# A change to a kernel

A Trainium2 kernel in raw Bass. Each change is traced through the code before it is run; then its result is given, and at the end why.

## The inputs

From the reference program:

~~~python
D_MODEL = 1024
BATCH = 1
SEQ = 1024
DEPTH = 2
N_MIXERS = 2
N_CONV_LAYERS = (DEPTH + N_MIXERS - 1) // N_MIXERS
N_MLA_LAYERS = DEPTH // N_MIXERS
CONV_WIDTH = 3
N_HEADS = 8
Q_LORA_RANK = 384
KV_LORA_RANK = 256
QK_NOPE_DIM = 128
QK_ROPE_DIM = 64
QK_HEAD_DIM = QK_NOPE_DIM + QK_ROPE_DIM
V_HEAD_DIM = 128
LATENT_DIM = Q_LORA_RANK + KV_LORA_RANK + QK_ROPE_DIM
ROPE_THETA = 10000.0
Q_BLOCK = 128
N_GROUPS = 8
EXPERTS_PER_GROUP = 8
N_EXPERTS = N_GROUPS * EXPERTS_PER_GROUP
TOP_K = 2
D_FF_EXPERT = 384
MOE_BLOCK = 128
RMS_EPS = 1e-6
MAX_POS_OFFSET = 1024
kernel_name = 'hybrid_conv_mla_hier_moe_encoder'
_drawn_inputs = setup_inputs
def setup_inputs(seed: int = 0) -> dict:
    key = jax.random.key(seed)
    ks = iter(jax.random.split(key, 32))
    f32 = jnp.float32
    def w(shape, fan_in):
        return jax.random.normal(next(ks), shape, f32) * (fan_in ** -0.5)
    def gain(shape):
        return 1.0 + 0.02 * jax.random.normal(next(ks), shape, f32)
    x = jax.random.normal(next(ks), (BATCH, SEQ, D_MODEL), f32)
    offsets = jax.random.randint(next(ks), (BATCH, 1), 0, MAX_POS_OFFSET, dtype=jnp.int32)
    positions = offsets + jnp.arange(SEQ, dtype=jnp.int32)[None, :]
    nc, nm, L = N_CONV_LAYERS, N_MLA_LAYERS, DEPTH
    return {
        'x': x,
        'positions': positions,
        'conv_norm_w': gain((nc, D_MODEL)),
        'conv_w_in': w((nc, D_MODEL, 3 * D_MODEL), D_MODEL),
        'conv_k': w((nc, CONV_WIDTH, D_MODEL), CONV_WIDTH),
        'conv_w_out': w((nc, D_MODEL, D_MODEL), D_MODEL),
        'mla_norm_w': gain((nm, D_MODEL)),
        'mla_w_down': w((nm, D_MODEL, LATENT_DIM), D_MODEL),
        'mla_q_lat_norm': gain((nm, Q_LORA_RANK)),
        'mla_kv_lat_norm': gain((nm, KV_LORA_RANK)),
        'mla_w_q_up': w((nm, Q_LORA_RANK, N_HEADS * QK_HEAD_DIM), Q_LORA_RANK),
        'mla_w_kv_up': w((nm, KV_LORA_RANK, N_HEADS * (QK_NOPE_DIM + V_HEAD_DIM)), KV_LORA_RANK),
        'mla_q_head_norm': gain((nm, QK_HEAD_DIM)),
        'mla_k_head_norm': gain((nm, QK_HEAD_DIM)),
        'mla_w_out': w((nm, N_HEADS * V_HEAD_DIM, D_MODEL), N_HEADS * V_HEAD_DIM),
        'ffn_norm_w': gain((L, D_MODEL)),
        'router_w_group': w((L, D_MODEL, N_GROUPS), D_MODEL),
        'router_b_group': 0.01 * jax.random.normal(next(ks), (L, N_GROUPS), f32),
        'router_w_expert': w((L, D_MODEL, N_EXPERTS), D_MODEL),
        'router_b_expert': 0.01 * jax.random.normal(next(ks), (L, N_EXPERTS), f32),
        'exp_w_gate': w((L, N_EXPERTS, D_MODEL, D_FF_EXPERT), D_MODEL),
        'exp_w_up': w((L, N_EXPERTS, D_MODEL, D_FF_EXPERT), D_MODEL),
        'exp_w_down': w((L, N_EXPERTS, D_FF_EXPERT, D_MODEL), D_FF_EXPERT),
    }
def setup_inputs(seed=0):
    import zlib
    import numpy as np
    out = dict(_drawn_inputs(seed))
    spreads = {}
    factors = {'mla_norm_w': 8.0,
     'mla_q_lat_norm': 8.0,
     'mla_kv_lat_norm': 8.0,
     'mla_q_head_norm': 8.0,
     'mla_k_head_norm': 8.0,
     'router_b_group': 5.728,
     'router_b_expert': 4.174}
    for name, (base, spread) in spreads.items():
        noise = np.random.default_rng([zlib.crc32(name.encode()), seed]).standard_normal(out[name].shape)
        drawn = base * np.exp(spread * noise) if base else spread * noise
        out[name] = __import__('jax').numpy.asarray(drawn.astype(out[name].dtype))
    for name, factor in factors.items():
        out[name] = (out[name] * factor).astype(out[name].dtype)
    return out
~~~

## The kernel

This version passes the check below. Parts that the changes do not touch are left out, as marked.

~~~python
from contextlib import ExitStack
import numpy as np
import concourse.bass as bass
from concourse import mybir
F32 = mybir.dt.float32
I32 = mybir.dt.int32
BF16 = mybir.dt.bfloat16
F32R = mybir.dt.float32r
ALU = mybir.AluOpType
ACT = mybir.ActivationFunctionType
X = mybir.AxisListType.X
P = 128
D, S = 1024, 1024
KD = D // P
NT = S // P
# ... lines 16 to 20 left out
KF = FF // P
RANKS = 64
MAXR = 2 * S // RANKS
NH, NOPE, ROPE, VD = 8, 128, 64, 128
QD = NOPE + ROPE
QL, KVL = 384, 256
LAT = QL + KVL + ROPE
# ... lines 28 to 34 stand in the diff
    if isinstance(value, int) and value <= 0:
        return
    eng.wait_ge(sem, value)
class Chain:
    def __init__(self, eng, sem):
        self.eng, self.sem, self.base, self.n = eng, sem, 0, 0
    def at(self, base):
        self.base, self.n = base, 0
    def mark(self, ins):
        ins.then_inc(self.sem, 1)
        self.n += 1
    def sync(self, ins=None):
        if ins is not None:
            self.mark(ins)
        self.eng.wait_ge(self.sem, self.base + self.n)
class Core:
    def __init__(self, nc, ins, out, ctx):
# ... lines 52 to 57 left out
        self.hT = sb("hT", [P, KD, S])
        self.rows_at = -(-nc.sbuf_base // 32) * 32
        assert self.rows_at == self.hT_at + 4 * KD * S
        self.rows = sb("rows", [P, 4, D])
# ... lines 62 to 65 left out
        self.ident = sb("ident", [P, P])
        self.before = sb("before", [P, P], BF16)
# ... lines 68 to 89 left out
        self.arena = sb("arena", [P, self.arena_words])
        self.route_words = 2996
        at = self.arena_words - self.route_words
# ... lines 93 to 104 left out
        self.whole_arena = self.arena[:, :]
# ... lines 106 to 109 left out
        self.ps = ctx.enter_context(nc.psum_tensor("ps", [P, 8, BANK], F32))
        self.h_rows = nc.dram_tensor("h_rows", [S, D], F32, kind="Internal").ap()
        self.y_rows = nc.dram_tensor("y_rows", [2 * S, D], F32, kind="Internal").ap()
    def typed(self, name, at, shape, dt, place=None):
        place = self.arena_at if place is None else place
        t = self.nc.alloc_sbuf_tensor_at(name, shape, dt, offset=place + 4 * at)
        return t[tuple(slice(None) for _ in shape)]
    def carve(self, place=None):
        at = [0]
# ... lines 119 to 132 left out
        piece.at = at
        return piece
def bc(ap, axis, n):
    a = ap.unsqueeze(axis)
    shape = list(a.shape)
    shape[axis] = n
    return a.broadcast_to(shape)
# ... lines 140 to 149 left out
class Norm:
    def __init__(self, c, sems, which, route, banks, logit_bank=None, split=None):
# ... lines 152 to 156 left out
        self.squares = sems("norm_squares")
        self.var_ready = sems("norm_var_ready")
        self.rstd_ready = sems("norm_rstd_ready")
        self.rows_ready = sems("norm_rows_ready")
# ... lines 161 to 168 left out
    def act_squares(self, act, t):
# ... lines 170 to 175 left out
        act.activation(c.rows[:, t % 4, :], c.x[:, t, :], ACT.Square,
                       accum_out=c.sumsq[:, t:t + 1]).then_inc(self.squares, 1)
    def dve_var(self, dve, t):
        c = self.c
        dve.wait_ge(self.squares, t + 1)
# ... lines 181 to 187 left out
    def act_rows(self, act, t):
        c = self.c
        act.wait_ge(self.rstd_ready, t + 1)
        row, xt = c.rows[:, t % 4, :], c.x[:, t, :]
        if self.route:
            row = row.rearrange("p (h m j) -> p m h j", h=2, j=4)
            xt = xt.rearrange("p (m h j) -> p m h j", h=2, j=4)
        act.activation(row, xt, ACT.Copy, scale=c.rstd[:, t:t + 1]).then_inc(self.rows_ready, 1)
# ... lines 196 to 239 left out
    def dve_evacuate_split(self, dve, t):
# ... lines 241 to 247 left out
        for g in range(2):
            dve.wait_ge(self.high_ready, 2 * t + g + 1)
            for j in range(4):
                k = 4 * g + j
                ins = dve.scalar_tensor_tensor(out=self.split[:, 1, k, cols], in0=c.ps[:, self.banks[g], j * P:(j + 1) * P],
# ... lines 253 to 255 left out
    def pe_route(self, pe, t):
        c = self.c
        wait(pe, self.logits_copied, t)
        at = (t % 2) * P
# ... lines 260 to 265 left out
    def act_logits(self, act, t):
# ... lines 267 to 269 left out
        at = (t % 2) * P
        act.activation(c.logits[:, t, :], c.ps[:, self.logit_bank, at:at + NL],
                       ACT.Copy, scale=c.rstd[:, t:t + 1]).then_inc(self.logits_copied, 1)
    def dve_route(self, dve, t):
# ... lines 274 to 276 left out
        ts = slice(t, t + 2)
# ... lines 278 to 320 left out
        for k in range(2):
            at = 2 * (k * NT + t)
# ... lines 323 to 360 left out
class OutProjection:
# ... lines 362 to 460 left out
    def pe_program(self, pe, y_ready):
        c = self.c
        def product(t, h):
            n = 2 * t + h
            wait(pe, self.x_added, n - 3)
            bank = c.ps[:, n % 4, :]
# ... lines 467 to 499 left out
def conv_phase(c, experts, places):
# ... lines 501 to 541 left out
    x_low_ready = sems("x_low_ready")
# ... lines 543 to 552 left out
    with nc.Block() as block:
# ... lines 554 to 644 left out
        def _(act):
# ... lines 646 to 662 left out
            def squares(t):
                wait(act, x_squares, t - 3)
                act.activation(c.rows[:, t % 4, :], c.x[:, t, :], ACT.Square, accum_out=c.sumsq[:, t:t + 1]).then_inc(x_squares, 1)
# ... lines 666 to 698 left out
        def _(dve):
            def low_x(t):
                for g in range(2):
                    dve.wait_ge(x_high_ready, 2 * t + g + 1)
                    for j in range(4):
                        k, cols = 4 * g + j, slice(t * P, (t + 1) * P)
                        last = dve.scalar_tensor_tensor(out=hT_split[:, LOW, k, cols],
                                                        in0=c.ps[:, TURN_BANKS[t][g], j * P:(j + 1) * P],
                                                        scalar=c.norm_w[:, 0, k:k + 1], in1=hT_split[:, HIGH, k, cols],
                                                        op0=ALU.mult, op1=ALU.subtract)
                    last.then_inc(x_low_ready, 1)
            def find_var(t):
                dve.wait_ge(x_squares, t + 1)
                dve.tensor_scalar(c.var[:, t:t + 1], c.sumsq[:, t:t + 1], 1.0 / D, EPS,
                                  ALU.mult, ALU.add).then_inc(x_var_ready, 1)
# ... lines 714 to 760 left out
        def _(pe):
            pe.wait_ge(consts, N_CONST)
            def turn_x(t):
                pe.wait_ge(x_loaded[t], 16)
                for g in range(2):
                    if t >= 4:
                        pe.wait_ge(x_low_ready, 2 * (t - 1 if t > 4 else 0) + g + 1)
                    for j in range(4):
                        k = 4 * g + j
                        last = pe.transpose(c.ps[:, TURN_BANKS[t][g], j * P:(j + 1) * P],
                                            c.x[:, t, k * P:(k + 1) * P], c.ident[:, :])
                    last.then_inc(x_turned, 1)
# ... lines 773 to 781 left out
            def multiply(ct):
                for h in range(HT):
                    n = HT * ct + h
                    wait(pe, z_half, n - 1)
                    wait(pe, gb_scaled, n - 1)
                    if isinstance(n, int) and n < HT:
                        pe.wait_ge(x_low_ready, 2 * NT // HT * (n + 1))
# ... lines 789 to 814 left out
class LatentPlaces:
    LOW_AT, HIGH_AT, RING_AT, EARLY_AT = 7296, 7296 + KD * LAT, 7296 + 2 * KD * LAT, 23680
    def __init__(self, c, sems):
        self.c = c
        self.w_lat = c.arena[:, 0:KD * LAT].rearrange("p (k m) -> p k m", m=LAT)
        self.w_high = c.typed("w_lat_high", self.HIGH_AT, [P, KD, LAT], F32R)
        self.w_low = c.typed("w_lat_low", self.LOW_AT, [P, KD, LAT], F32R)
# ... lines 822 to 829 stand in the diff
        self.qk_gain = c.attn_gain[:, KQ + KKV:]
        self.rope_gain = c.rope_gain
        self.piece_t = piece
# ... lines 833 to 836 left out
        self.y_loaded = [sems(f"y_pair_loaded{i}") for i in range(Y_RING)]
# ... lines 838 to 840 left out
    def load_small(self, sp):
        c, ins, loaded = self.c, self.c.ins, self.small_loaded
        sp.dma_start(c.pos_i[:, :], ins["positions"][0].rearrange("(t p) -> p t", p=P)).then_inc(loaded, 16)
        sp.dma_start(self.lat_gain[:, 0:KQ], ins["mla_q_lat_norm"][0].rearrange("(k p) -> p k", p=P)).then_inc(loaded, 16)
        sp.dma_start(self.lat_gain[:, KQ:KQ + KKV],
                     ins["mla_kv_lat_norm"][0].rearrange("(k p) -> p k", p=P)).then_inc(loaded, 16)
        for i, name in enumerate(("mla_q_head_norm", "mla_k_head_norm")):
            sp.dma_start(self.qk_gain[:, 2 * i:2 * i + 1], ins[name][0, 0:NOPE].rearrange("(p a) -> p a", a=1)).then_inc(loaded, 16)
            sp.dma_start(self.rope_gain[:, i, :], ins[name][0, NOPE:QD].partition_broadcast(P)).then_inc(loaded, 16)
    SMALL = 7
    def load_y(self, sp, t):
        src = self.c.y_rows.rearrange("(k t p) d -> t p k d", k=2, p=P)[t]
        sp.dma_start(self.y_pair[t % Y_RING], src).then_inc(self.y_loaded[t % Y_RING], 16)
# ... lines 854 to 857 left out
    def dve_low(self, dve):
        for k in range(KD):
            dve.wait_ge(self.high_ready, k + 1)
            dve.scalar_tensor_tensor(out=self.w_low[:, k, :], in0=self.w_lat[:, k, :],
                                     scalar=self.c.norm_w[:, 2, k:k + 1], in1=self.w_high[:, k, :],
                                     op0=ALU.mult, op1=ALU.subtract).then_inc(self.low_ready, 1)
def moe_phase(c, layer, experts, places=None):
# ... lines 865 to 867 left out
    last = places is None
# ... lines 869 to 938 left out
    with nc.Block() as block:
# ... lines 940 to 1178 left out
        def _(pe):
# ... lines 1180 to 1206 left out
            def turn_x(g, slot):
                pe.wait_ge(gather_done[slot], g * 8 + (16 - 8 * slot))
                pe.wait_ge(xT_ready, g + free(0))
                rows = gathered[:, slot, :].rearrange("p (m j) -> p j m", j=4)
                for j in range(4):
                    last_ = pe.transpose(c.ps[:, slot, j * P:(j + 1) * P], rows[:, j, :], c.ident[:, :])
                last_.then_inc(x_turned, 1)
# ... lines 1214 to 1224 left out
            def turn_h(g, slot):
                pe.wait_ge(gate_up_copied, g + done(0))
                pe.wait_ge(hidden_ready, g + free(0))
                rows = gate_up[:, slot, :].rearrange("p (m j) -> p j m", j=KF)
# ... lines 1229 to 1267 left out
def attention_phase(c, experts, places):
# ... lines 1269 to 1271 left out
    latT = piece(KQ + KKV, S)
    w_q = piece(2, KQ, QD)
    w_kv = piece(2, KKV, NOPE + VD)
    heads_at = (KQ + KKV) * S + 2 * (KQ * QD + KKV * (NOPE + VD))
    K_SETS = 3
    k_split = c.typed("k_split", heads_at, [P, 2, K_SETS, S], F32R)
# ... lines 1278 to 1289 stand in the diff
    q_k_rows = piece_r(2, 4, P)
    raw = piece_r(2, QD + NOPE + VD)
    junk = (piece_t(QD + NOPE), c.logits[:, :, :].rearrange("p t n -> p (t n)")[:, 0:QD + NOPE])
    rot = piece(4, ROPE)
    head_sumsq = piece_t(2, 2)
    head_sum2 = piece_t(2, 2)
    head_var = piece_t(2, 2)
    head_rstd = piece_t(2, 2)
    k_rope_sumsq = piece_t(NT, 2)
# ... lines 1299 to 1303 left out
    lat_var = piece_t(NT, 3)
    lat_rstd = piece_t(NT, 3)
    eps_var = piece_t(NT, 1)
# ... lines 1307 to 1322 stand in the diff
    w_out_low = c.typed("mla_w_out_low", 2 * KD * D, [P, 2, KD, BANK], F32R)
    y_split = c.typed("mla_y_split", 0, [P, 2, 2, KD, P], F32R)
    probs = c.rows
    oT = c.hT
    HR = ROPE // 2
    SCALE = float(QD) ** -0.5
# ... lines 1329 to 1333 left out
    sin_out = sems("sin_out")
# ... lines 1335 to 1338 left out
    x_low_ready = sems("x_low_ready")
    x_squares = sems("x_squares")
    x_var_ready = sems("x_var_ready")
    lat_products = sems("lat_products")
# ... lines 1343 to 1346 left out
    lat_scaled = sems("lat_scaled")
    lat_turned = sems("lat_turned")
    latT_ready = sems("latT_ready")
    k_rope_ready = sems("k_rope_ready")
    up_products = sems("up_products")
    raw_copied = sems("raw_copied")
    head_squares = sems("head_squares")
# ... lines 1354 to 1357 left out
    rows_ready = sems("rows_ready")
    v_copied = sems("v_copied")
# ... lines 1360 to 1363 left out
    qk_turned = sems("qk_turned")
    qkT_ready = sems("qkT_ready")
# ... lines 1366 to 1381 left out
    freqs = (10000.0 ** (-np.arange(0, ROPE, 2) / ROPE)).astype(np.float32)
    TWO_PI = 2 * np.pi
    PI_A = float(np.float32(6.28125))
    PI_B = float(np.float32(np.round((TWO_PI - PI_A) * 2**22) / 2**22))
    PI_C = float(np.float32(TWO_PI - PI_A - PI_B))
    ROUND = 1.5 * 2.0**23
# ... lines 1388 to 1394 stand in the diff
    with nc.Block() as block:
        @block.sync
        def _(sp):
            def load_head(h, slot):
                w = ins["mla_w_q_up"][0].rearrange("(k p) (h m) -> p k h m", p=P, h=NH)
                sp.dma_start(w_q[:, slot, :, :], w[:, :, bass.ds(h, 1), :].rearrange("p k a m -> p (k a) m")
# ... lines 1401 to 1407 left out
            for t in range(Y_RING, NT):
                sp.wait_ge(x_squares, t - Y_RING + 1)
                places.load_y(sp, t)
            with sp.Fori(1, NH // 2) as pair:
                for slot in range(2):
                    sp.wait_ge(up_products, NT * (2 * pair + slot - 1))
                    load_head(2 * pair + slot, slot)
            sp.wait_ge(up_products, TILES)
            sp.wait_ge(scores, 2 * (TILES - NT))
# ... lines 1417 to 1419 left out
        def _(pool):
            for i in range(HR):
                pool.memset(inv_freq[:, i:i + 1], float(freqs[i])).then_inc(freq_set, 1)
# ... lines 1423 to 1429 stand in the diff
                h, i, slot = p // NT, p % NT, p % 2
                pool.wait_ge(head_var_ready, p + 1)
                pool.tensor_tensor(head_rstd[:, slot, :], head_var[:, slot, :], c.minus_half[:, 0:2],
# ... lines 1433 to 1455 stand in the diff
        def _(act):
            def split_x(t):
                for g in range(2):
                    act.wait_ge(x_turned, 2 * t + g + 1)
                    act.activation(hT_split[:, t % 2, HIGH, 4 * g:4 * g + 4, :],
                                   c.ps[:, X_BANKS[g], :].rearrange("p (a m) -> p a m", m=P), ACT.Copy
                                   ).then_inc(x_high_ready, 1)
            def square_x(t):
                act.wait_ge(x_added, t + 1)
                act.activation(places.y_pair[t % Y_RING][:, 0, :], c.x[:, t, :], ACT.Square,
                               accum_out=c.sumsq[:, t:t + 1]).then_inc(x_squares, 1)
# ... lines 1467 to 1487 stand in the diff
                if t + 1 < NT:
                    split_x(t + 1)
                    square_x(t + 1)
                if t == TRIG_AT:
# ... lines 1492 to 1507 stand in the diff
                wait(act, probs_turned[1], s - 1)
                act.activation(probs[:, slot, :], c.ps[:, 2 * slot:2 * slot + 2, :].rearrange("p a b -> p (a b)"),
                               ACT.Exp, bias=minus_max[:, slot, :], scale=SCALE,
                               accum_out=row_sum[:, slot, :]).then_inc(exps, 1)
# ... lines 1512 to 1515 left out
            def high_probs(s):
                for g, used in enumerate((half_products, pair_products)):
                    act.wait_ge(probs_turned[g], s + 1)
                    wait(act, used, s // 2)
                    act.activation(probsT[:, HIGH, 4 * g:4 * g + 4, (s % 2) * P:(s % 2 + 1) * P],
                                   c.ps[:, PROB_BANKS[g], :].rearrange("p (a m) -> p a m", m=P),
                                   ACT.Copy).then_inc(p_high_ready[g], 1)
            def copy_out(q):
# ... lines 1524 to 1530 stand in the diff
                    exp(s)
                    high_probs(s - 1)
# ... lines 1533 to 1546 left out
        def _(dve):
            trig = Chain(dve, trig_step)
            def angles():
                dve.wait_ge(freq_set, HR + 3)
                dve.wait_ge(places.small_loaded, 16 * places.SMALL)
                trig.sync(dve.tensor_copy(pos_f, c.pos_i[:, :]))
                trig.sync(dve.tensor_tensor(angle, bc(pos_f, 2, HR), bc(inv_freq, 1, NT), ALU.mult))
                trig.sync(dve.tensor_scalar(turns_, angle, 1.0 / TWO_PI, ROUND, ALU.mult, ALU.add))
                trig.sync(dve.tensor_scalar(turns_, turns_, -ROUND, None, ALU.add))
            def reduce_angles():
                for part in (PI_A, PI_B, PI_C):
                    trig.sync(dve.scalar_tensor_tensor(out=angle, in0=turns_, scalar=-part, in1=angle,
                                                       op0=ALU.mult, op1=ALU.add))
            def sine_inputs():
                trig.sync(dve.tensor_scalar(turns_, angle, PI_MAX / 2, -TWO_PI, ALU.is_gt, ALU.mult))
                trig.sync(dve.scalar_tensor_tensor(out=turns_, in0=angle, scalar=TWO_PI / 4, in1=turns_,
                                                   op0=ALU.add, op1=ALU.add))
                dve.tensor_scalar(angle, angle, PI_MAX, -PI_MAX, ALU.min, ALU.max).then_inc(sin_in, 1)
                dve.tensor_scalar(turns_, turns_, PI_MAX, -PI_MAX, ALU.min, ALU.max).then_inc(sin_in, 1)
            def combine(t):
                dve.wait_ge(places.y_loaded[t % Y_RING], 16 * (t // Y_RING + 1))
                for k in range(2):
                    wait(dve, pair_added, t + 1 if k == 1 else 0)
                    dve.scalar_tensor_tensor(out=c.x[:, t, :], in0=places.y_pair[t % Y_RING][:, k, :],
                                             scalar=c.gates[:, k, t:t + 1], in1=c.x[:, t, :], op0=ALU.mult,
                                             op1=ALU.add).then_inc((pair_added, x_added)[k], 1)
            def low_x(t):
                for g in range(2):
                    dve.wait_ge(x_high_ready, 2 * t + g + 1)
                    ks = slice(4 * g, 4 * g + 4)
                    dve.tensor_tensor(hT_split[:, t % 2, LOW, ks, :],
                                      c.ps[:, X_BANKS[g], :].rearrange("p (a m) -> p a m", m=P),
                                      hT_split[:, t % 2, HIGH, ks, :], ALU.subtract).then_inc(x_low_ready, 1)
            def x_var(t):
                dve.wait_ge(x_squares, t + 1)
                dve.tensor_scalar(lat_var[:, t, 2:3], c.sumsq[:, t:t + 1], 1.0 / D, EPS,
                                  ALU.mult, ALU.add).then_inc(x_var_ready, 1)
                dve.tensor_scalar(eps_var[:, t, :], c.sumsq[:, t:t + 1], EPS / D, EPS * EPS,
                                  ALU.mult, ALU.add).then_inc(x_var_ready, 1)
            def find_lat_var(t):
                dve.wait_ge(lat_squares, 2 * t + 2)
                dve.wait_ge(x_var_ready, 2 * t + 2)
                for i, width in enumerate((QL, KVL)):
                    last = dve.scalar_tensor_tensor(out=lat_var[:, t, i:i + 1], in0=lat_sumsq[:, t, i:i + 1],
                                                    scalar=1.0 / width, in1=eps_var[:, t, :], op0=ALU.mult, op1=ALU.add)
# ... lines 1592 to 1622 stand in the diff
                    a, b = half * HR, (half + 1) * HR
                    o = (1 - half) * HR
# ... lines 1625 to 1639 stand in the diff
                wait(dve, head_rstd_ready, p - 1)
                dve.tensor_tensor(head_sum2[:, slot, :], head_sumsq[:, slot, :], k_rope_sumsq[:, p % NT, :],
                                  ALU.add).then_inc(head_step, 1)
                dve.wait_ge(head_step, p + 1)
                dve.tensor_scalar(head_var[:, slot, :], head_sum2[:, slot, :], 1.0 / QD, EPS,
                                  ALU.mult, ALU.add).then_inc(head_var_ready, 1)
# ... lines 1646 to 1660 stand in the diff
                dve.wait_ge(qk_turned, p + 1)
                q_high, k_high = q_split[:, HIGH, :, cols], k_split[:, par, 0:2, cols]
                dve.tensor_copy(q_high, turned[:, 0:2, :]).then_inc(qk_high_ready, 1)
                dve.tensor_tensor(k_high, turned[:, 2:4, :], bc(qk_gain[:, 2:4], 2, P), ALU.mult).then_inc(qk_high_ready, 1)
# ... lines 1665 to 1670 left out
                dve.tensor_tensor(below, turned[ROPE:P, 3, :], below, ALU.subtract).then_inc(qkT_ready, 1)
            def find_max(s):
                slot = s % 2
                for half in range(2):
                    dve.wait_ge(scores, 2 * s + half + 1)
                    dve.tensor_reduce(row_max[:, slot, half:half + 1], c.ps[:, 2 * slot + half, :],
                                      X, ALU.max).then_inc(max_found, 1)
# ... lines 1678 to 1680 left out
            def low_probs(s, g):
                dve.wait_ge(p_high_ready[g], s + 1)
                out = slice((s % 2) * P, (s % 2 + 1) * P)
                dve.tensor_tensor(probsT[:, LOW, 4 * g:4 * g + 4, out],
                                  c.ps[:, PROB_BANKS[g], :].rearrange("p (a m) -> p a m", m=P),
                                  probsT[:, HIGH, 4 * g:4 * g + 4, out], ALU.subtract).then_inc(p_low_ready[g], 1)
            def invert(s):
                dve.wait_ge(exps, s + 1)
# ... lines 1689 to 1701 stand in the diff
                    if s + AHEAD_TURN < TILES:
                        rotate(s + AHEAD_TURN)
                    invert(s)
# ... lines 1705 to 1716 left out
                if s + AHEAD_UP < TILES:
                    find_var(s + AHEAD_UP)
            for g in range(2):
                low_probs(TILES - 1, g)
            dve.wait_ge(router_loaded, 16 * 4)
# ... lines 1722 to 1735 stand in the diff
                for g in range(2):
                    for j in range(4):
                        k = 4 * g + j
                        last = pe.transpose(c.ps[:, X_BANKS[g], j * P:(j + 1) * P],
                                            c.x[:, t, k * P:(k + 1) * P], c.ident[:, :])
                    last.then_inc(x_turned, 1)
            def latents(t, part):
                m0, m1 = ((0, QL), (QL, LAT))[part]
                bank = 2 * (t % 2) + part
                for k in range(KD):
                    if part == 0 and k % 4 == 0:
                        pe.wait_ge(x_low_ready, 2 * t + k // 4 + 1)
                    for a, b in PARTS:
                        w = (w_lat_high, w_lat_low)[b]
# ... lines 1750 to 1783 stand in the diff
                q = slice(s % NT * P, (s % NT + 1) * P)
                for half in range(2):
                    if s % NT == 0:
                        pe.wait_ge(qkT_ready, s + 4 * (half + 1))
                    keys = slice(half * BANK, (half + 1) * BANK)
# ... lines 1789 to 1795 left out
            def turn_probs(s, turned):
                pe.wait_ge(probs_ready, s + 1)
                pe.wait_ge(qkT_ready, turned)
                for g in range(2):
                    wait(pe, p_low_ready[g], s)
                    for j in range(4):
                        kt = 4 * g + j
# ... lines 1803 to 1805 left out
            def weigh(q, part):
                if part == 0:
                    pe.wait_ge(v_copied, NT * (q // 4 + 1))
                    wait(pe, pair_copied, q)
# ... lines 1810 to 1827 stand in the diff
                    weigh(s // 2 - 1, 1)
                if s > 0:
                    turn_probs(s - 1, min(s + AHEAD_TURN - 1 + 1, TILES))
                if s + AHEAD_UP < TILES:
                    up(s + AHEAD_UP)
                if s % 2 == 0 and s > 0:
                    weigh(s // 2 - 1, 0)
                if s + AHEAD_TURN < TILES:
                    wait(pe, p_low_ready[0], s)
# ... lines 1837 to 1843 left out
    sems.all += places.sems.all
    sems.clear()
def build_trunk(nc, ins, out):
    with ExitStack() as ctx:
# ... lines 1848 to 1850 left out
        places = LatentPlaces(c, Sems(nc, "latent"))
# ... lines 1852 to 1872 left out
~~~

## The check

Each version is built for the chip and then run in the instruction-level simulator with its race detector on. The run must end, and the outputs must be finite and agree with the reference within bounds. A version can fail by a data race, a semaphore race, a deadlock, NaN or inf, wrong values, a read of memory that it has not written, or a refusal by the build. The simulator fills memory that was never written with NaN and refuses most reads of bytes that still belong to an earlier tile.

## Change 1, to the kernel above

~~~diff
--- before.py
+++ after.py
@@ -28,7 +28,7 @@
 KQ, KKV = QL // P, KVL // P
 HIGH, LOW = 0, 1
 PARTS = ((HIGH, HIGH), (HIGH, LOW), (LOW, HIGH))
-Y_RING = 6
+Y_RING = 3
 AHEAD, DOWN_AHEAD = 8, 8
 GU_SLOTS, DOWN_SLOTS = 4, 4
 def wait(eng, sem, value):
@@ -822,8 +822,8 @@
         def ring(words):
             return [words[:, i * 2 * D:(i + 1) * 2 * D].rearrange("p (k d) -> p k d", d=D) for i in range(2)]
         hT = c.hT[:, :, :].rearrange("p k s -> p (k s)")
-        self.y_pair = (ring(c.arena[:, self.RING_AT:self.RING_AT + 4 * D]) + ring(hT[:, 4 * D:8 * D])
-                       + ring(c.rows[:, :, :].rearrange("p a d -> p (a d)")))
+        self.y_pair = ring(hT[:, 4 * D:8 * D]) + [c.arena[:, self.RING_AT:self.RING_AT + 2 * D]
+                                                  .rearrange("p (k d) -> p k d", d=D)]
         self.hT_split = c.typed("hT_tile_split", 0, [P, 2, 2, KD, P], F32R, c.hT_at)
         piece = c.carve(c.turned[:, :, :, :].rearrange("p a k m -> p (a k m)"))
         self.lat_gain = c.attn_gain[:, 0:KQ + KKV]
@@ -1278,12 +1278,19 @@
     q_split = c.typed("q_split", heads_at + 2 * K_SETS * S, [P, 2, 2, S], F32R)
     v_at = heads_at + (2 * K_SETS + 4) * S
     V_RING = 3 * NT
-    v_split = c.typed("v_split", v_at, [P, 2, V_RING, VD], F32R)
+    v_split = c.typed("v_split", v_at, [P, V_RING, 2, VD], F32R)
+    V_FIRST = 12
+    raw_early = c.whole_arena[:, v_at + 20 * 2 * VD:v_at + 20 * 2 * VD + 2 * (QD + NOPE + VD)].rearrange(
+        "p (i m) -> p i m", i=2)
+    assert places.RING_AT + 2 * D == v_at + V_FIRST * 2 * VD
+    assert v_at + 20 * 2 * VD + 2 * (QD + NOPE + VD) <= places.EARLY_AT
     probsT = c.typed("probsT", v_at + 2 * V_RING * VD, [P, 2, NT, 2 * P], F32R)
     piece = c.carve(c.whole_arena[:, v_at + 2 * V_RING * VD + 4 * NT * P:])
     piece_t, rope_gain = places.piece_t, places.rope_gain
     lat_gain, qk_gain = places.lat_gain, places.qk_gain
-    piece_r = c.carve(c.rows[:, 2:4, :].rearrange("p a d -> p (a d)"))
+    rows_words = c.rows[:, :, :].rearrange("p a d -> p (a d)")
+    rows_early = rows_words.rearrange("p (i j m) -> p i j m", i=NT, j=4)
+    piece_r = c.carve(rows_words[:, 2 * D:])
     k_rope = piece_t(NT, ROPE)
     cos_q = piece_t(NT, ROPE)
     sin_q = piece_t(NT, ROPE)
@@ -1307,16 +1314,14 @@
     early_piece = c.carve(c.whole_arena[:, places.EARLY_AT:])
     lat_rows = early_piece(2, QL + KVL)
     k_raw = early_piece(NT, ROPE)
-    k_tables = c.carve(c.whole_arena[:, places.EARLY_AT + early_piece.at[0]:])
-    lat_junk = early_piece(2, QL + KVL)
     pos_f = early_piece(NT)
     inv_freq = early_piece(ROPE // 2)
     angle = early_piece(NT, ROPE // 2)
     turns_ = early_piece(NT, ROPE // 2)
     sine = early_piece(NT, ROPE // 2)
     cosine = early_piece(NT, ROPE // 2)
-    k_tmp = k_tables(NT, ROPE)
-    k_tmp2 = k_tables(NT, ROPE)
+    k_tmp = early_piece(NT, ROPE)
+    k_tmp2 = early_piece(NT, ROPE)
     hT_split, w_lat_high, w_lat_low = places.hT_split, places.w_high, places.w_low
     w_out = c.arena[:, 0:KD * D].rearrange("p (h k d) -> p h k d", h=2, k=KD)
     w_out_high = c.typed("mla_w_out_high", KD * D, [P, 2, KD, BANK], F32R)
@@ -1388,7 +1393,17 @@
     PI_MAX = float(np.nextafter(np.float32(np.pi), np.float32(0)))
     LAST = NH - 1
     X_BANKS = (4, 7)
-    TRIG_AT = 5
+    TRIG_AT = 2
+    LAT_BANK, EARLY_BANK = 5, 6
+    EARLY_QK_BANKS = (7, 4)
+    def q_k_place(p):
+        return rows_early[:, p, :, :] if p < NT else q_k_rows[:, p % 2, :, :]
+    def raw_place(p):
+        return (raw_early if p < NT else raw)[:, p % 2, :]
+    def up_bank(p):
+        return EARLY_BANK if p < AHEAD_UP else 4
+    def v_place(p):
+        return (p + V_FIRST) % V_RING
     PROB_BANKS = (5, 6)
     TILES = NH * NT
     AHEAD_UP, AHEAD_TURN = NT + 1, NT
@@ -1423,7 +1438,7 @@
             pool.memset(k_rope_sumsq[:, :, 0:1], 0.0).then_inc(freq_set, 1)
             for i in (1, 3):
                 pool.memset(qk_gain[:, i:i + 1], 1.0).then_inc(freq_set, 1)
-            for t in range(NT):
+            def find_lat_rstd(t):
                 pool.wait_ge(lat_var_ready, t + 1)
                 pool.tensor_tensor(lat_rstd[:, t, :], lat_var[:, t, :], c.minus_half[:, :], ALU.pow).then_inc(lat_rstd_ready, 1)
             def head_tile(p):
@@ -1433,23 +1448,29 @@
                                    ALU.pow).then_inc(head_rstd_ready, 1)
                 pool.wait_ge(raw_copied, p + 1)
                 pool.wait_ge(head_rstd_ready, p + 1)
-                wait(pool, qk_turned, p - 1)
-                q_row, k_row, k_rot = (q_k_rows[:, slot, j, :] for j in (0, 2, 3))
+                if p >= NT:
+                    pool.wait_ge(qk_turned, p - 1)
+                q_row, k_row, k_rot = (q_k_place(p)[:, j, :] for j in (0, 2, 3))
+                row = raw_place(p)
                 wait(pool, rot_step, 3 * (p - 1))
-                pool.tensor_scalar(rot[:, 2 + slot, :], raw[:, slot, NOPE:QD], head_rstd[:, slot, 0:1], None,
+                pool.tensor_scalar(rot[:, 2 + slot, :], row[:, NOPE:QD], head_rstd[:, slot, 0:1], None,
                                    ALU.mult).then_inc(rope_scaled, 1)
-                pool.tensor_scalar(q_row, raw[:, slot, 0:NOPE], head_rstd[:, slot, 0:1], None, ALU.mult)
-                pool.tensor_scalar(k_row, raw[:, slot, QD:QD + NOPE], head_rstd[:, slot, 1:2], None, ALU.mult)
+                pool.tensor_scalar(q_row, row[:, 0:NOPE], head_rstd[:, slot, 0:1], None, ALU.mult)
+                pool.tensor_scalar(k_row, row[:, QD:QD + NOPE], head_rstd[:, slot, 1:2], None, ALU.mult)
                 pool.tensor_scalar(k_rot.rearrange("p (a m) -> p a m", a=2), bc(k_rope[:, i, :], 1, 2),
                                    head_rstd[:, slot, 1:2], None, ALU.mult).then_inc(rows_scaled, 1)
                 if i == 0:
                     wait(pool, pair_products, 4 * (h - 2))
-                value = raw[:, slot, QD + NOPE:]
-                high = v_split[:, HIGH, p % V_RING, :]
+                value = row[:, QD + NOPE:]
+                high = v_split[:, v_place(p), HIGH, :]
                 pool.tensor_copy(high, value).then_inc(v_high_ready, 1)
                 pool.wait_ge(v_high_ready, p + 1)
-                pool.tensor_tensor(v_split[:, LOW, p % V_RING, :], value, high, ALU.subtract).then_inc(v_copied, 1)
-            for p in range(TILES):
+                pool.tensor_tensor(v_split[:, v_place(p), LOW, :], value, high, ALU.subtract).then_inc(v_copied, 1)
+            for t in range(NT):
+                find_lat_rstd(t)
+                if t >= 2:
+                    head_tile(t - 2)
+            for p in range(NT - 2, TILES):
                 head_tile(p)
             out_projection.pool_program(pool)
         @block.scalar
@@ -1467,21 +1488,36 @@
             def finish_lat(t):
                 a, b = 2 * (t % 2), 2 * (t % 2) + 1
                 act.wait_ge(lat_products, 2 * t + 2)
-                act.activation(lat_junk[:, t % 2, 0:QL], c.ps[:, a, 0:QL], ACT.Square,
+                wait(act, lat_turned, 2 * (t - 1))
+                act.activation(lat_rows[:, t % 2, 0:QL], c.ps[:, a, 0:QL], ACT.Square,
                                accum_out=lat_sumsq[:, t, 0:1]).then_inc(lat_squares, 1)
-                act.activation(lat_junk[:, t % 2, QL:], c.ps[:, b, 0:KVL], ACT.Square,
+                act.activation(lat_rows[:, t % 2, QL:], c.ps[:, b, 0:KVL], ACT.Square,
                                accum_out=lat_sumsq[:, t, 1:2]).then_inc(lat_squares, 1)
                 act.wait_ge(lat_rstd_ready, t + 1)
-                wait(act, lat_turned, 2 * (t - 1))
                 act.activation(lat_rows[:, t % 2, 0:QL], c.ps[:, a, 0:QL], ACT.Copy,
                                scale=lat_rstd[:, t, 0:1]).then_inc(lat_scaled, 1)
                 act.activation(lat_rows[:, t % 2, QL:], c.ps[:, b, 0:KVL], ACT.Copy,
                                scale=lat_rstd[:, t, 1:2]).then_inc(lat_scaled, 1)
                 act.activation(k_raw[:, t, :], c.ps[:, b, KVL:KVL + ROPE], ACT.Copy,
                                scale=lat_rstd[:, t, 2:3]).then_inc(lat_scaled, 1)
+            def squares(p):
+                slot = p % 2
+                act.wait_ge(up_products, p + 1)
+                wait(act, rows_ready, p - 1)
+                wait(act, v_copied, p - 1)
+                bank = c.ps[:, up_bank(p), :]
+                act.activation(junk[slot][:, 0:QD], bank[:, 0:QD], ACT.Square,
+                               accum_out=head_sumsq[:, slot, 0:1]).then_inc(head_squares, 1)
+                act.activation(junk[slot][:, QD:], bank[:, QD:QD + NOPE], ACT.Square,
+                               accum_out=head_sumsq[:, slot, 1:2]).then_inc(head_squares, 1)
+                if p == NT:
+                    act.wait_ge(qk_turned, NT)
+                act.activation(raw_place(p), bank[:, 0:QD + NOPE + VD], ACT.Copy).then_inc(raw_copied, 1)
             for t in range(NT + 1):
                 if t >= 1:
                     finish_lat(t - 1)
+                if t >= 3:
+                    squares(t - 3)
                 if t == 0:
                     split_x(0)
                     square_x(0)
@@ -1492,16 +1528,6 @@
                     for i, (src, dst) in enumerate(((angle, sine), (turns_, cosine))):
                         act.wait_ge(sin_in, i + 1)
                         act.activation(dst, src, ACT.Sin).then_inc(sin_out, 1)
-            def squares(p):
-                slot = p % 2
-                act.wait_ge(up_products, p + 1)
-                wait(act, rows_ready, p - 1)
-                wait(act, v_copied, p - 1)
-                act.activation(junk[slot][:, 0:QD], c.ps[:, 4, 0:QD], ACT.Square,
-                               accum_out=head_sumsq[:, slot, 0:1]).then_inc(head_squares, 1)
-                act.activation(junk[slot][:, QD:], c.ps[:, 4, QD:QD + NOPE], ACT.Square,
-                               accum_out=head_sumsq[:, slot, 1:2]).then_inc(head_squares, 1)
-                act.activation(raw[:, slot, :], c.ps[:, 4, 0:QD + NOPE + VD], ACT.Copy).then_inc(raw_copied, 1)
             def exp(s):
                 slot = s % 2
                 act.wait_ge(bias_ready, s + 1)
@@ -1524,7 +1550,7 @@
                 act.wait_ge(pair_products, q + 1)
                 act.activation(oT[:, q // 4, (q % 4) * 2 * P:(q % 4 + 1) * 2 * P], c.ps[:, 7, 0:2 * P],
                                ACT.Copy).then_inc(pair_copied, 1)
-            for p in range(AHEAD_UP):
+            for p in range(NT - 2, AHEAD_UP):
                 squares(p)
             for s in range(TILES):
                 if s % 2 == 1:
@@ -1592,31 +1618,12 @@
                     if i == 0:
                         last.then_inc(lat_step, 1)
                 last.then_inc(lat_var_ready, 1)
-            def finish_lat(t):
-                for g, (k0, n) in enumerate(((0, KQ), (KQ, KKV))):
-                    dve.wait_ge(lat_turned, 2 * t + g + 1)
-                    dve.tensor_tensor(latT[:, k0:k0 + n, t * P:(t + 1) * P],
-                                      c.ps[:, 5 + g, 0:n * P].rearrange("p (a m) -> p a m", m=P),
-                                      bc(lat_gain[:, k0:k0 + n], 2, P), ALU.mult).then_inc(latT_ready, 1)
-            trig_parts = {2: angles, 3: reduce_angles, 4: sine_inputs}
-            combine(0)
-            low_x(0)
-            combine(1)
-            x_var(0)
-            for t in range(NT + 2):
-                if 1 <= t < NT + 1:
-                    find_lat_var(t - 1)
-                if t >= 2:
-                    finish_lat(t - 2)
-                if t + 2 < NT:
-                    combine(t + 2)
-                if t + 1 < NT:
-                    low_x(t + 1)
-                    x_var(t + 1)
-                if t in trig_parts:
-                    trig_parts[t]()
-            dve.wait_ge(sin_out, 2)
-            dve.wait_ge(lat_scaled, 3 * NT)
+            def finish_lat(t, g):
+                k0, n = ((0, KQ), (KQ, KKV))[g]
+                dve.wait_ge(lat_turned, 2 * t + g + 1)
+                dve.tensor_tensor(latT[:, k0:k0 + n, t * P:(t + 1) * P],
+                                  c.ps[:, LAT_BANK, 0:n * P].rearrange("p (a m) -> p a m", m=P),
+                                  bc(lat_gain[:, k0:k0 + n], 2, P), ALU.mult).then_inc(latT_ready, 1)
             def tables(cos_w, sin_w, gain):
                 g = rope_gain[:, gain, :]
                 for half in range(2):
@@ -1625,15 +1632,15 @@
                     trig.mark(dve.tensor_tensor(cos_w[:, :, a:b], cosine, bc(g[:, a:b], 1, NT), ALU.mult))
                     trig.mark(dve.scalar_tensor_tensor(out=sin_w[:, :, a:b], in0=sine, scalar=(-1.0, 1.0)[half],
                                                        in1=bc(g[:, o:o + HR], 1, NT), op0=ALU.mult, op1=ALU.mult))
-            tables(cos_q, sin_q, 0)
-            tables(k_tmp, k_tmp2, 1)
-            trig.sync()
-            trig.mark(dve.tensor_tensor(k_tmp, k_tmp, k_raw, ALU.mult))
-            trig.mark(dve.tensor_tensor(k_tmp2[:, :, 0:HR], k_tmp2[:, :, 0:HR], k_raw[:, :, HR:], ALU.mult))
-            trig.sync(dve.tensor_tensor(k_tmp2[:, :, HR:], k_tmp2[:, :, HR:], k_raw[:, :, 0:HR], ALU.mult))
-            trig.sync(dve.tensor_tensor(k_rope, k_tmp, k_tmp2, ALU.add))
-            trig.sync(dve.tensor_tensor(k_tmp, k_raw, k_raw, ALU.mult))
-            trig.sync(dve.tensor_reduce(k_rope_sumsq[:, :, 1], k_tmp, X, ALU.add))
+            def rope_of_keys(t0, t1):
+                ts = slice(t0, t1)
+                dve.wait_ge(lat_scaled, 3 * t1)
+                trig.mark(dve.tensor_tensor(k_tmp[:, ts, :], k_tmp[:, ts, :], k_raw[:, ts, :], ALU.mult))
+                trig.mark(dve.tensor_tensor(k_tmp2[:, ts, 0:HR], k_tmp2[:, ts, 0:HR], k_raw[:, ts, HR:], ALU.mult))
+                trig.sync(dve.tensor_tensor(k_tmp2[:, ts, HR:], k_tmp2[:, ts, HR:], k_raw[:, ts, 0:HR], ALU.mult))
+                trig.sync(dve.tensor_tensor(k_rope[:, ts, :], k_tmp[:, ts, :], k_tmp2[:, ts, :], ALU.add))
+                trig.sync(dve.tensor_tensor(k_tmp[:, ts, :], k_raw[:, ts, :], k_raw[:, ts, :], ALU.mult))
+                trig.sync(dve.tensor_reduce(k_rope_sumsq[:, ts, 1], k_tmp[:, ts, :], X, ALU.add))
             def find_var(p):
                 slot = p % 2
                 dve.wait_ge(head_squares, 2 * p + 2)
@@ -1646,15 +1653,49 @@
             def rotate(p):
                 slot, i = p % 2, p % NT
                 dve.wait_ge(rope_scaled, p + 1)
-                wait(dve, qk_turned, p - 1)
+                if p >= NT:
+                    dve.wait_ge(qk_turned, p - 1)
                 rope_in = rot[:, 2 + slot, :]
                 dve.tensor_tensor(rot[:, 0, 0:HR], rope_in[:, HR:], sin_q[:, i, 0:HR], ALU.mult).then_inc(rot_step, 1)
                 dve.tensor_tensor(rot[:, 0, HR:], rope_in[:, 0:HR], sin_q[:, i, HR:], ALU.mult).then_inc(rot_step, 1)
                 dve.tensor_tensor(rot[:, 1, :], rope_in, cos_q[:, i, :], ALU.mult).then_inc(rot_step, 1)
                 dve.wait_ge(rot_step, 3 * p + 3)
-                dve.tensor_tensor(q_k_rows[:, slot, 1, :].rearrange("p (a m) -> p a m", a=2), bc(rot[:, 0, :], 1, 2),
+                dve.tensor_tensor(q_k_place(p)[:, 1, :].rearrange("p (a m) -> p a m", a=2), bc(rot[:, 0, :], 1, 2),
                                   bc(rot[:, 1, :], 1, 2), ALU.add).then_inc(rows_ready, 1)
                 dve.wait_ge(rows_ready, p + 1)
+            combine(0)
+            low_x(0)
+            combine(1)
+            x_var(0)
+            for t in range(NT + 1):
+                if t >= 2:
+                    finish_lat(t - 2, 0)
+                if t >= 1:
+                    find_lat_var(t - 1)
+                if t + 2 < NT:
+                    combine(t + 2)
+                if t >= 2:
+                    finish_lat(t - 2, 1)
+                if t + 1 < NT:
+                    low_x(t + 1)
+                    x_var(t + 1)
+                if t == 0:
+                    angles()
+                if t == 1:
+                    reduce_angles()
+                    sine_inputs()
+                if t == 3:
+                    dve.wait_ge(sin_out, 2)
+                    tables(cos_q, sin_q, 0)
+                    tables(k_tmp, k_tmp2, 1)
+                    trig.sync()
+                    rope_of_keys(0, 2)
+                if t >= 4:
+                    rope_of_keys(t - 2, t - 1)
+                if t >= 3:
+                    find_var(t - 3)
+                if t >= 4:
+                    rotate(t - 4)
             def split_qk(p, bank):
                 par, cols = p // NT % 2, slice(p % NT * P, (p % NT + 1) * P)
                 turned = c.ps[:, bank, :].rearrange("p (j m) -> p j m", m=P)
@@ -1689,13 +1730,24 @@
                 dve.reciprocal(row_rec[:, s % 2, :], row_sum[:, s % 2, :]).then_inc(rec_ready, 1)
             dve.tensor_tensor(qk_gain[:, 2:3], qk_gain[:, 2:3], qk_gain[:, 0:1], ALU.mult).then_inc(gain_joined, 1)
             dve.wait_ge(gain_joined, 1)
-            for p in range(AHEAD_UP):
-                find_var(p)
-                if p >= 1:
-                    rotate(p - 1)
-                if p >= 2:
-                    split_qk(p - 2, 5 + p % 2)
-            split_qk(NT - 1, 5 + (NT - 1) % 2)
+            dve.wait_ge(lat_products, 2 * NT)
+            def split_early(p):
+                split_qk(p, EARLY_QK_BANKS[p % 2])
+            split_early(0)
+            finish_lat(NT - 1, 0)
+            split_early(1)
+            finish_lat(NT - 1, 1)
+            rope_of_keys(NT - 1, NT)
+            find_var(NT - 2)
+            rotate(NT - 3)
+            split_early(2)
+            find_var(NT - 1)
+            rotate(NT - 2)
+            split_early(3)
+            find_var(NT)
+            rotate(NT - 1)
+            for p in range(4, NT):
+                split_early(p)
             for s in range(TILES):
                 find_max(s)
                 if s % 2 == 1:
@@ -1722,14 +1774,14 @@
             out_projection.dve_program(dve)
         @block.tensor
         def _(pe):
-            def turn_latents(t):
+            def turn_latents(t, g):
+                k0, n = ((0, KQ), (KQ, KKV))[g]
                 pe.wait_ge(lat_scaled, 3 * t + 3)
-                for g, (k0, n) in enumerate(((0, KQ), (KQ, KKV))):
-                    wait(pe, latT_ready, 2 * t + g - 1)
-                    for j in range(n):
-                        last = pe.transpose(c.ps[:, 5 + g, j * P:(j + 1) * P],
-                                            lat_rows[:, t % 2, (k0 + j) * P:(k0 + j + 1) * P], c.ident[:, :])
-                    last.then_inc(lat_turned, 1)
+                wait(pe, latT_ready, 2 * t + g)
+                for j in range(n):
+                    last = pe.transpose(c.ps[:, LAT_BANK, j * P:(j + 1) * P],
+                                        lat_rows[:, t % 2, (k0 + j) * P:(k0 + j + 1) * P], c.ident[:, :])
+                last.then_inc(lat_turned, 1)
             def turn_x(t):
                 pe.wait_ge(x_added, t + 1)
                 wait(pe, x_low_ready, 2 * t)
@@ -1750,34 +1802,41 @@
                         last = pe.matmul(c.ps[:, bank, 0:m1 - m0], hT_split[:, t % 2, a, k, :], w[:, k, m0:m1],
                                          start=(k == 0 and a == b), stop=(k == KD - 1 and a == LOW))
                 last.then_inc(lat_products, 1)
-            turn_x(0)
-            for t in range(NT):
-                wait(pe, lat_scaled, 3 * (t - 1))
-                latents(t, 0)
-                if t + 1 < NT:
-                    turn_x(t + 1)
-                latents(t, 1)
-                if t >= 1:
-                    turn_latents(t - 1)
             def up(p):
                 h, i, slot = p // NT, p % NT, p // NT % 2
                 wait(pe, raw_copied, p)
                 if i == 0:
                     pe.wait_ge(head_w_loaded[slot], 32 * (h // 2 + 1))
+                if p < NT:
+                    pe.wait_ge(latT_ready, 2 * p + 2)
+                bank = c.ps[:, up_bank(p), :]
                 lat_cols = slice(i * P, (i + 1) * P)
                 for k in range(KQ):
-                    pe.matmul(c.ps[:, 4, 0:QD], latT[:, k, lat_cols], w_q[:, slot, k, :],
+                    pe.matmul(bank[:, 0:QD], latT[:, k, lat_cols], w_q[:, slot, k, :],
                               start=(k == 0), stop=(k == KQ - 1))
                 for k in range(KKV):
-                    last = pe.matmul(c.ps[:, 4, QD:QD + NOPE + VD], latT[:, KQ + k, lat_cols], w_kv[:, slot, k, :],
+                    last = pe.matmul(bank[:, QD:QD + NOPE + VD], latT[:, KQ + k, lat_cols], w_kv[:, slot, k, :],
                                      start=(k == 0), stop=(k == KKV - 1))
                 last.then_inc(up_products, 1)
             def turn_qk(p, bank):
                 pe.wait_ge(rows_ready, p + 1)
                 pe.wait_ge(rows_scaled, p + 1)
                 for j in range(4):
-                    last = pe.transpose(c.ps[:, bank, j * P:(j + 1) * P], q_k_rows[:, p % 2, j, :], c.ident[:, :])
+                    last = pe.transpose(c.ps[:, bank, j * P:(j + 1) * P], q_k_place(p)[:, j, :], c.ident[:, :])
                 last.then_inc(qk_turned, 1)
+            turn_x(0)
+            for t in range(NT):
+                wait(pe, lat_scaled, 3 * (t - 1))
+                latents(t, 0)
+                if t >= 2:
+                    turn_latents(t - 2, 1)
+                if t + 1 < NT:
+                    turn_x(t + 1)
+                latents(t, 1)
+                if t >= 1:
+                    turn_latents(t - 1, 0)
+                if t >= 2:
+                    up(t - 2)
             def score(s):
                 h, slot = s // NT, s % 2
                 wait(pe, exps, s - 1)
@@ -1810,18 +1869,28 @@
                 pe.wait_ge(p_low_ready[part], 2 * q + 2)
                 for kt in range(4 * part, 4 * part + 4):
                     for a, b in PARTS:
-                        last = pe.matmul(c.ps[:, 7, 0:2 * P], v_split[:, a, (q // 4 * NT + kt) % V_RING, :], probsT[:, b, kt, :],
+                        last = pe.matmul(c.ps[:, 7, 0:2 * P], v_split[:, v_place(q // 4 * NT + kt), a, :], probsT[:, b, kt, :],
                                          start=(kt == 0 and a == b), stop=(kt == NT - 1 and a == LOW))
                 last.then_inc((half_products, pair_products)[part], 1)
-            for p in range(AHEAD_UP):
-                if p < NT:
-                    pe.wait_ge(latT_ready, 2 * p + 2)
-                up(p)
+            def turn_early(p):
                 if p == 0:
-                    turn_latents(NT - 1)
-                if p >= 1:
-                    wait(pe, qkT_ready, p - 2)
-                    turn_qk(p - 1, 5 + (p - 1) % 2)
+                    pe.wait_ge(x_low_ready, 2 * NT)
+                wait(pe, qkT_ready, p - 1)
+                turn_qk(p, EARLY_QK_BANKS[p % 2])
+            turn_latents(NT - 2, 1)
+            turn_early(0)
+            turn_early(1)
+            turn_latents(NT - 1, 0)
+            up(NT - 2)
+            turn_early(2)
+            turn_latents(NT - 1, 1)
+            turn_early(3)
+            up(NT - 1)
+            turn_early(4)
+            turn_early(5)
+            up(NT)
+            turn_early(6)
+            turn_early(7)
             for s in range(TILES):
                 score(s)
                 if s % 2 == 1 and s > 1:
~~~

### Trace

1. Hunks in order.
- `Y_RING` goes 6 to 3, changing the load loop, `y_pair` and the `y_loaded` list.
- `y_pair` becomes two slots in hT words 4D..8D and one arena slot at `RING_AT`.
- `v_split` becomes [V_RING, 2, VD] and is rotated by `V_FIRST = 12`. `raw_early` and `rows_early` are new.
- `lat_junk` goes away; `k_tmp` and `k_tmp2` move into `early_piece`.
- `TRIG_AT` goes 5 to 2. Bank 5 holds the latent turns, bank 6 the first nine `up` tiles, banks 7 and 4 the early q/k turns.
- Pool, Activation, Vector and Tensor programs interleave head tiles 0..5 with latents; the rest of head 0 follows in a new prologue.

2. Arena words. heads_at = 5120 + 2·(576+512) = 7296. k_split is 7296..13440, q_split 13440..17536, v_at = 17536. RING_AT = 7296 + 11264 = 18560, and its slot ends at 20608 = v_at + 12·256, so the first assert holds. Early v places 12..19 are 20608..22656. `raw_early` is 22656..23552, under EARLY_AT = 23680. The early pieces total 1280+512+8+32+1024+1024 = 3880, ending at 27560; the later `piece` starts at 23680+4096 = 27776. The regions are disjoint while both are live.

3. Does tile 8, at v place 20 (22656..22912), overwrite a live `raw_early` slot 0? That slot's last reader is Pool tile 6. Tile 8 needs `raw_copied` 9, and `squares(8)` has `wait(act, v_copied, p - 1)` = 7, so tile 6 has completed. Tile 9 at place 21 touches slot 1; `squares(9)` waits for 8, which covers tile 7. Places 0..11 overlap w_high and the y slot, but are first written at tile 12, after every latent product.

4. Rows. `rows_early` gives tile p words 512p. `q_k_rows` (2048..3072) lies on tiles 4 and 5, `raw` (3072..3968) on tiles 6 and 7. `squares(8)` writes raw slot 0 over tile 6, behind `act.wait_ge(qk_turned, NT)`. Pool tile 8 waits for `qk_turned` 7, which covers tile 4, and also sits behind raw_copied 9. The exp writes to rows 0 and 1 follow score(0), which needs `qkT_ready` 8. No early row is overwritten unread.

5. Removed `qk_turned` waits for p < NT. The row slots are unique, so nothing is reused there. The rot slots remain guarded by `wait(pool, rot_step, 3 * (p - 1))`. Is the head_rstd slot safe? Writing p follows head_var_ready p+1, then squares(p), then v_copied p-1, so tile p-2's reads are over.

6. y ring. `load_y(t)` waits for x_squares t-2, so square_x(t-3) has finished with slot t%3; it follows x_added, so both halves were read. Trip t=1: combine(3) needs square_x(0), which Activation issues at trip 0. The first three loads stand in lines left out.

7. Latent squares now land in `lat_rows[:, t % 2]`. The `lat_turned` 2(t-1) wait moved above them, covering both turns of tile t-2. The Copies over the same words sit behind lat_rstd_ready t+1, which descends from both squares' increments. That orders the same-engine overwrite.

8. Bank 5 sequence on Tensor: (0,0); (0,1),(1,0); ... (5,1),(6,0); then (6,1),(7,0),(7,1). Counts are 2t+g+1, matching Vector's waits. Each turn waits for `latT_ready` 2t+g, meaning the previous one was evacuated. Vector evacuates in the same order.

9. Middle trip t=5 for a cycle.
- Tensor: latents(5,0) needs lat_scaled 12 and x_low_ready up to 12 from Vector trip 4. turn(3,1) needs finish(3,0), the head of Vector trip 5, which needs turn(3,0) from Tensor trip 4. turn_x(6) needs x_added 7 from trip 4. turn(4,0) needs finish(3,1). up(3) needs raw_copied 3, squares(2).
- Activation: finish_lat(4) needs Pool rstd(4), behind head_tile(1), fed by find_var(1) at Vector trip 4. squares(2) needs up(2) from Tensor trip 4 and rows_ready 1.
- Vector: low_x(6) needs split_x(6), after squares(2). rope_of_keys(3,4) needs lat_scaled 12. find_var(2) needs squares(2). rotate(1) needs head_tile(1).
All point backwards; no cycle.

10. First trips. Angles run at t=0 after 32+1+2 = 35 freq_set increments. sine_inputs runs at t=1, Sin at Activation trip 2, and `sin_out` is awaited at Vector trip 3. Tables finish through `trig.sync()`, then keys 0 and 1 are rotated before find_var(0). Trip 4 handles key 2 before find_var(1). Slices of k_tmp are disjoint by tile, and dependent steps have a sync between them.

11. Tail. Vector trip 8 covers finish(6,*), rope_of_keys(6,7), find_var(5), rotate(4). Then split 0, finish(7,0), split 1, finish(7,1).
- Tensor gives turn(6,1), early 0, early 1, turn(7,0), up(6), early 2 (qkT_ready 1, rows_ready 3), turn(7,1), early 3, up(7).
- early 4 needs split 2 and early 5 needs split 3; both precede find_var(8). up(8) needs squares(7).
- find_var(8) needs only the two Squares of squares(8), issued before its `qk_turned` wait. rotate(7), and splits 4 and 5 behind it, then free early 6 and 7, and those free the raw copy. No cycle closes.

12. Do the early splits overwrite latent weights? `dve.wait_ge(lat_products, 2 * NT)` precedes split_early(0), so w_low and w_high are dead.

13. Banks. early 0 waits for `x_low_ready` 16, so banks 4 and 7 are idle; reuse waits for qkT_ready p-1. up(9) takes bank 4 after score(0) waited for qkT_ready 8, so tile 7's split is done. Bank 6 passes from up(8) to turn_probs(0) behind raw_copied 9, awaited by up(9). Bank 5's last evacuation was awaited by up(7) with latT_ready 16. The PSUM collision rule of the Trainium skill (one bank and quadrant, two engines at once) is met everywhere printed.

14. v reuse: head 3 starts at place 36%24 = 12, head 0's slots, behind pair_products 4. Reader and writer both use `v_place`, HIGH/LOW on the third axis. The last head occupies places 20..23 and 0..3, words 22656..23680 and 17536..18560; formerly its halves were 18560..19584 and 21632..22656. `w_out_low` spans 16384..24576. Is it written only after the last weigh? Its waits are in lines left out; this stays open.

15. Operands: Pool touches only SBUF, and Tensor writes PSUM with at most 512 columns. The new views fit: rows_early uses 8·512 = 4096 words, piece_r 1920 of 2048.

16. Weighing: the printed waits close every new overlap and the prologue runs to completion. The riskiest new access is the raw copy of tile 8 over tile 6's early rows, closed by `act.wait_ge(qk_turned, NT)`. Remaining doubt: the unseen output-projection waits against the rotated v ring, and the unseen first y loads. Either would most likely show as a race. The forecast is a pass.

Verdict before the run: it passes the check (chance of passing: 77 in 100).

### Result

The version passed the check. It also gave the right result on a Trainium2 chip.

## Why change 1 passed

A near version deadlocked:

~~~text
DeadlockException: Deadlock detected!
simulate(): machine quiescent with 49 timeline(s) still parked — deadlock:
  core 0 I-14709: parked on SemWait { wait: SyncWait { sync_type: semaphore, id: 146, ant_name: Some("mla_up_products"), wait_mode: sem_ge_reg, wait_value: None, wait_reg: Some("SP_tmp_3833") }, receive_overhead_ns: 0 }
  core 0 I-4009: parked on SemWait { wait: SyncWait { sync_type: semaphore, id: 140, ant_name: Some("mla_lat_var_ready"), wait_mode: sem_ge_imm, wait_value: Some(7), wait_reg: None }, receive_overhead_ns: 35 }
[cut]
~~~

From that version to this one:

~~~diff
--- before.py
+++ after.py
@@ -1506,6 +1506,4 @@
                 wait(act, rows_ready, p - 1)
                 wait(act, v_copied, p - 1)
-                if p == NT:
-                    act.wait_ge(qk_turned, NT)
                 bank = c.ps[:, up_bank(p), :]
                 act.activation(junk[slot][:, 0:QD], bank[:, 0:QD], ACT.Square,
@@ -1513,4 +1511,6 @@
                 act.activation(junk[slot][:, QD:], bank[:, QD:QD + NOPE], ACT.Square,
                                accum_out=head_sumsq[:, slot, 1:2]).then_inc(head_squares, 1)
+                if p == NT:
+                    act.wait_ge(qk_turned, NT)
                 act.activation(raw_place(p), bank[:, 0:QD + NOPE + VD], ACT.Copy).then_inc(raw_copied, 1)
             for t in range(NT + 1):
@@ -1654,5 +1654,6 @@
                 slot, i = p % 2, p % NT
                 dve.wait_ge(rope_scaled, p + 1)
-                wait(dve, qk_turned, p - 1)
+                if p >= NT:
+                    dve.wait_ge(qk_turned, p - 1)
                 rope_in = rot[:, 2 + slot, :]
                 dve.tensor_tensor(rot[:, 0, 0:HR], rope_in[:, HR:], sin_q[:, i, 0:HR], ALU.mult).then_inc(rot_step, 1)
~~~

The riskiest place is a wait on `qk_turned` met before the Tensor program can raise it. Every early q/k turn comes after the Tensor latent loop, starting with `turn_early(0)`.

In the near version `rotate(2)`, in Vector trip 6, waited for `qk_turned` 1. Vector then never reached `find_lat_var(6)` in trip 7, which gives `lat_var_ready` 7, and that is the value the message shows unmet. Nor did it reach `finish_lat(5, 0)`, so Tensor's `turn_latents(5, 1)` lacked `latT_ready` 11 and the loop could not end. The message prints only two of 49 parked timelines, so the Vector/Tensor pair is worked out from the code. Here `if p >= NT:` keeps the wait out. `rows_early` gives each of the eight tiles its own rows, so nothing is reused.

The near version held a second cycle, not run separately. `squares(8)` waited for `qk_turned` 8 before its Squares. That needs `turn_early(7)`, hence `rotate(7)`, which Vector issues after `find_var(NT)`, and that waits for those Squares. The wait now guards only the raw copy, which is what overwrites tile 6's rows.

The deciding rule comes from the code: an in-order program must not wait for work that depends on its own later instructions.

The trace in hindsight. The forecast was right. Step 11 decided it for the tail: it saw that `find_var(8)` needs only the two Squares issued before the `qk_turned` wait. Step 9 ran trip 5 and found no cycle. Step 5 treated the removed waits as a matter of slot reuse and did not say that keeping the one in `rotate` would stop Vector at `rotate(2)`. Steps 6 and 14 left the first y loads and the output-projection waits open because those lines are left out. The run settles both for the simulator, and the chip run gave the right result.

To carry over. When work is moved into an earlier loop, check each wait it carries against where the producing program now raises that semaphore; a slot-reuse wait that was harmless can close a cycle, and can go if the slots are made distinct or another wait already covers the reuse.
